# A change to a kernel

A Trainium2 kernel in raw Bass. Each change is traced through the code before it is run; then its result is given, and at the end why.

## The inputs

From the reference program:

~~~python
D_MODEL = 1024
BATCH = 1
SEQ = 512
DEPTH = 1
CHUNK = 64
HEAD_DIM = 64
CONV_GROUPS = 8
CONV_DIM = CONV_GROUPS * HEAD_DIM
RWKV_HEADS = 8
RWKV_DIM = RWKV_HEADS * HEAD_DIM
MIX_DIM = CONV_DIM + RWKV_DIM
CONV_K = 3
DECAY_RANK = 64
ICLR_RANK = 64
GATE_RANK = 160
D_FF = 2816
RWKV_COLS = 3 * RWKV_DIM + DECAY_RANK + ICLR_RANK + GATE_RANK
IN_COLS = 3 * CONV_DIM + RWKV_COLS
RMS_EPS = 1e-6
GN_EPS = HEAD_DIM * 1e-5
DEPTH_2 = 2
Q_BLOCK = 128
EPS = 1e-6
GLA_HEADS = 4
GLA_DK = 64
GLA_DV = 128
GLA_RANK = 16
GLA_TAU = 16.0
DSA_HEADS = 4
DSA_HD = 128
IDX_HEADS = 8
IDX_HD = 64
TOPK_MAX = 256
DIFF_HEADS = 4
DIFF_HD = 64
BR_W = 512
N_BRANCH = 3
N_IN = int(sum(SIZES))
SPLIT_AT = [int(s) for s in np.cumsum(SIZES)[:-1]]
F32 = jnp.float32
_drawn_inputs = setup_inputs
def setup_inputs(seed=0):
    out = dict(first_inputs(seed))
    for name, value in second_inputs(seed + 1).items():
        if name != "x":
            out[name + "_2"] = value
    return out
def setup_inputs(seed=0):
    import zlib
    import numpy as np
    out = dict(_drawn_inputs(seed))
    spreads = {}
    factors = {'w2': 2.688,
     'a0': 2.822,
     'k_k': 5.236,
     'k_a': 4.63,
     'lnx_w': 5.042,
     'lnx_b': 7.663,
     'post_mix_g': 2.888,
     'pre_ffn_g': 2.881,
     'ffn_conv_b': 4.502,
     'post_ffn_g': 4.039,
     'norm_g_2': 3.809,
     'gla_ba_2': 3.949,
     'gla_norm_g_2': 8.0,
     'dsa_qn_g_2': 8.0,
     'dsa_kn_g_2': 8.0,
     'diff_qn_g_2': 8.0,
     'diff_kn_g_2': 8.0,
     'diff_lq1_2': 4.373,
     'diff_lk1_2': 8.0,
     'diff_lq2_2': 3.369,
     'diff_lk2_2': 8.0}
    for name, (base, spread) in spreads.items():
        noise = np.random.default_rng([zlib.crc32(name.encode()), seed]).standard_normal(out[name].shape)
        drawn = base * np.exp(spread * noise) if base else spread * noise
        out[name] = __import__('jax').numpy.asarray(drawn.astype(out[name].dtype))
    for name, factor in factors.items():
        out[name] = (out[name] * factor).astype(out[name].dtype)
    return out
~~~

## The kernel

This version passes the check below. Parts that the changes do not touch are left out, as marked.

~~~python
import concourse.bass as bass
from concourse import mybir
F32 = mybir.dt.float32
F32R = mybir.dt.float32r
ALU = mybir.AluOpType
ACT = mybir.ActivationFunctionType
AX_X = mybir.AxisListType.X
P = 128
T = 512
D = 1024
TT = T // P
KT = D // P
RMS_EPS = 1e-6
BASE = 16544
PW = 256
# ... lines 16 to 28 left out
    at, out = 0, {}
# ... lines 30 to 42 left out
        self.k0 = k0
# ... lines 44 to 58 left out
    def key(self, step):
        return step if self.stage is None or step[0] in SHARED else (self.stage, step)
    def counted(self, step):
        self.n += 1
        step = self.key(step)
        assert step not in self.steps.found, step
        self.steps.found[step] = (self.name, self.n)
# ... lines 66 to 72 left out
    def at(self, step):
        known = self.steps.known
        return known.found[self.key(step)][1] if known else 0
# ... lines 76 to 81 left out
    def so_far(self):
        return self.n if self.steps.known else 0
    def wait_ge(self, sem, value):
        if self.covered.get(sem.name, 0) < value:
            self.covered[sem.name] = value
            self.eng.wait_ge(sem, value)
# ... lines 88 to 92 left out
        at = [start]
# ... lines 94 to 102 left out
    take, at = area(BASE)
# ... lines 104 to 126 left out
    take, at = area(m.arena)
# ... lines 128 to 150 left out
    m.S = take("state", [P, 2, JT, CK])
# ... lines 152 to 157 left out
    take, at = area(shared)
# ... lines 159 to 182 left out
    take, at = area(m.low_at)
# ... lines 184 to 188 left out
    take, at = area(shared)
    bt_at = at[0]
    m.BT = [take("b_tokens0", [P, JT, P])]
    m.KT = take("k_tokens", [P, JT, P])
# ... lines 193 to 200 left out
    take, at = area(m.low_at)
# ... lines 202 to 214 left out
    take, at = area(m.APR_at)
# ... lines 216 to 226 left out
    take, at = area(m.arena)
# ... lines 228 to 233 left out
    take, at = area(m.arena)
# ... lines 235 to 304 left out
    for half in range(2):
# ... lines 306 to 317 left out
    for half in range(2):
# ... lines 319 to 352 left out
    def key(self, step, *t):
        return ("seam", self.name, step) + t
    def bank(self, t, q):
        return 2 * t + q if self.post is not None else 4 + 2 * (t % 2) + q
def whole(m, t):
    return m.PS[:, 2 * t:2 * t + 2, :].rearrange("p a b -> p (a b)")
def row_sum(act, m, seam, t, src, k, step):
# ... lines 360 to 363 left out
    act.eng.activation(m.stat[:, k + 1, t:t + 1], m.stat[:, k, t:t + 1], ACT.Sqrt, bias=m.eps[:, 0:1],
                       scale=1.0 / D).then_inc(act.done, 1)
# ... lines 366 to 391 left out
def post_add(dve, m, seam, t):
# ... lines 393 to 402 left out
    dve.eng.tensor_tensor(seam.x[:, t, :], seam.x[:, t, :], seam.out[:, :], ALU.add).then_inc(dve.done, 1)
    dve.counted(seam.key("x", t))
def half_add(dve, m, seam, t):
    dve.wait_ge(dve.done, dve.so_far())
    dve.wait_ge(dve.sems["pe"], dve.at(seam.key("out", t)))
    dve.eng.tensor_tensor(seam.x[:, t, 2 * PW:D], m.PS[:, t, :], seam.x[:, t, 2 * PW:D], ALU.add).then_inc(dve.done, 1)
# ... lines 409 to 436 left out
        last = pe.eng.matmul(out[q, :], m.ind[:, kind, q], x[:, j, :], start=begin, stop=end, skip_group_check=True)
# ... lines 438 to 460 left out
class Banks:
    def __init__(self, pe):
        self.pe, self.reader = pe, {}
    def use(self, bank, reader):
        if bank in self.reader:
            owner, value = self.reader[bank]
            self.pe.wait_ge(self.pe.sems[owner], value)
        known = self.pe.steps.known
        self.reader[bank] = known.found[self.pe.key(reader)] if known else ("pe", 0)
def turn(pe, m, banks, step, bank, reader, blocks, rows=P, at=0):
    banks.use(bank, reader)
    m.bank[pe.key(step)] = bank
    for i, b in enumerate(blocks):
        n = b.shape[1]
        last = pe.eng.transpose(m.PS[0:n, bank, rows * i:rows * i + rows], b, m.ident[at:at + rows, at:at + rows])
# ... lines 476 to 483 left out
def mixer(m, A, done, sems, seam):
    pe_done, act_done, dve_done, pool_done = (done[n] for n in ("pe", "act", "dve", "pool"))
    PS = m.PS
# ... lines 487 to 490 left out
    panels += [(w_in, c + PW * i, PW) for i in range(2) for c in (0, 2 * BR, BR)]
    NPROJ = len(panels)
    CONV = 8
    fill_steps = filler(CONV + 1, 10)
    panels += [(w_out, 0, PW) for i in range(4)]
# ... lines 496 to 510 left out
    def bank(p, i):
        return i if p >= CONV else 2 * (p % 2) + i
    def tok(s):
        return slice(CK * s, CK * s + CK)
# ... lines 515 to 528 left out
    def sync(E):
        sp = E.eng
        for t in range(TT):
            sp.dma_start(m.x1[:, t, :], A["x"][0, P * t:P * t + P, :]).then_inc(x_loaded[t], 16)
            E.moved(("x first", t), f"x_loaded{t}", 1)
        for p in range(NP):
            src, c, w = panels[p]
            s = src.rearrange("(k q) n -> q k n", q=P)
            if p == 1:
                sp.dma_start(m.w1[:, :, :], s[:, :, c:c + w]).then_inc(w1_loaded, 16)
# ... lines 539 to 543 left out
            if p < NPROJ:
                for k in (0, 4):
                    sp.dma_start(view(m.raw, p)[:, k:k + 4, :], s[:, k:k + 4, c:c + w]).then_inc(w_loaded[g % 2], 16)
            else:
                k0, c = JT * ((p - NPROJ) // 2), T * ((p - NPROJ) % 2)
                for k in (0, 2):
                    sp.dma_start(view(m.raw, p)[:, k:k + 2, :], s[:, k0 + k:k0 + k + 2, c:c + T]).then_inc(
                        w_loaded[g % 2], 16)
            E.moved(("w raw", g), f"w_loaded{g % 2}", 2)
            if p == NP - 1:
# ... lines 554 to 556 left out
                for i in range(2):
# ... lines 558 to 560 left out
                    for h in range(2):
                        sp.dma_start(m.first_up[i][0][:, :].rearrange("p (k n) -> p k n", k=KT)[:, :, P * h:P * h + P],
# ... lines 563 to 565 left out
                for t in range(TT):
                    sp.dma_start(m.x[:, t, :], A["x"][0, P * t:P * t + P, :]).then_inc(x_loaded[t], 16)
                    E.moved(("x again", t), f"x_loaded{t}", 1)
                sp.dma_start(seam.post[:, :], A["post_mix_g"].partition_broadcast(P)).then_inc(gain_loaded, 16)
                sp.dma_start(seam.pre[:, :], A["pre_ffn_g"].partition_broadcast(P)).then_inc(gain_loaded, 16)
# ... lines 571 to 574 left out
    def tensor(E, banks):
        pe = E.eng
        aux = [0]
        def aux_bank(reader):
            b = 4 + aux[0] % 4
            aux[0] += 1
            banks.use(b, reader)
# ... lines 582 to 591 left out
        def panel(p, only=None):
            E.wait_ge(*E.point(("w lo", p)))
            H, L = view(m.wh, p), view(m.wl, p)
            for i in range((panels[p][2] + P - 1) // P):
# ... lines 596 to 598 left out
                b, c = 2 * (p % 2) + i, slice(P * i, P * i + n)
                banks.use(b, ("evac", p, i))
                project(E, m, (lambda k: H[:, k, c], lambda k: L[:, k, c]),
# ... lines 602 to 605 left out
        def gates():
# ... lines 607 to 609 left out
            for j in range(JT):
                r = slice(RS * j, RS * j + RS)
# ... lines 612 to 617 left out
        for j in range(4):
            banks.use(4 + j, ("n1", "lo", j))
# ... lines 620 to 631 left out
        c0 = slice(0, P), slice(P, 2 * P)
        for i in range(2):
            banks.use(i, ("evac", 0, i))
        banks.use(2, ("evac", 1, 0))
# ... lines 636 to 678 left out
        panel(3, only=1)
        panel(4, only=0)
# ... lines 681 to 684 left out
        panel(4, only=1)
        panel(5, only=0)
# ... lines 687 to 693 left out
        panel(5, only=1)
# ... lines 695 to 699 left out
        panel(CONV, only=0)
# ... lines 701 to 703 left out
        panel(CONV, only=1)
# ... lines 705 to 707 left out
        def y_mean(t, b):
            E.wait_ge(dve_done, E.at(("y", 2 * t + 1)))
            banks.use(b, ("y centred", t))
# ... lines 711 to 713 left out
        def y_sums(t, b):
            E.wait_ge(act_done, E.at(("y sq", t)))
            banks.use(b, ("y var", t))
# ... lines 717 to 719 left out
        def y_spread(t, b):
            E.wait_ge(dve_done, E.at(("y rstd", t)))
            E.wait_ge(act_done, E.at(("spread rows", JT - 1)))
            banks.use(b, ("y scaled", t))
# ... lines 724 to 730 left out
        def fill(slot):
# ... lines 732 to 735 left out
            for p, i, k in steps:
                if k == 0:
                    E.wait_ge(*E.point(("w lo", p)))
                    banks.use(bank(p, i), ("evac", p, i))
                c = slice(P * i, P * i + P)
                H, L = view(m.wh, p), view(m.wl, p)
                last = project(E, m, (lambda q: H[:, q, c], lambda q: L[:, q, c]),
                               (lambda q: m.hH[:, q, :], lambda q: m.hL[:, q, :]), PS[:, bank(p, i), :], ks=[k])
# ... lines 744 to 752 left out
        def out_part(q, t, ks):
            p, tt, k0 = NPROJ + q, slice(P * t, P * t + P), JT * (q // 2)
            H, L = view(m.wh, p), view(m.wl, p)
            return project(E, m, (lambda k: m.hH[:, k, tt], lambda k: m.hL[:, k, tt]),
                           (lambda k: H[:, k - k0, :], lambda k: L[:, k - k0, :]), PS[:, 2 * t + q % 2, :],
                           ks=[k0 + k for k in ks])
        def out_mm(q, t):
            E.wait_ge(dve_done, E.at(("mix lo", q // 2, t)))
            if q < 2:
                banks.use(2 * t + q, seam.key("post out", t))
# ... lines 763 to 775 left out
        def scores_ab(c, b):
            for e in range(2):
                banks.use(b + e, ("AB", c))
# ... lines 779 to 791 left out
        def scores_1(c, b):
            for e in range(2):
                banks.use(b + e, ("RB", c))
# ... lines 795 to 801 left out
        def scores_23(c, b):
            for e in range(2):
                banks.use(b + e, ("RK", c))
# ... lines 805 to 814 left out
        def turn_x(c, l):
            b = 6 + c % 2
            banks.use(b, ("XT", c, l))
# ... lines 818 to 823 left out
        def level(u, l, b):
# ... lines 825 to 828 left out
            for d in range(2):
                banks.use(b + d, ("T", u, l))
# ... lines 831 to 837 left out
        def update(u, l, b):
            E.wait_ge(dve_done, E.at(("T", u, l)))
            for e in range(2):
                banks.use(b + e, ("X", u, l))
# ... lines 842 to 850 left out
        def kav(c):
            E.wait_ge(dve_done, E.at(("AK", c)))
            E.wait_ge(act_done, E.at(("v tokens", c)))
            banks.use(KR, ("y state", 2 * c + 1, 1))
            banks.use(KR + 1, ("rhs", 2 * c + 1))
# ... lines 856 to 879 left out
        def values(c):
# ... lines 881 to 883 left out
            for d in range(2):
                banks.use(SB + d, ("y", 2 * c + d))
# ... lines 886 to 897 left out
        def state_sa(s):
# ... lines 899 to 901 left out
            for e in range(2):
                banks.use(TB + e, ("sa", s))
# ... lines 904 to 925 left out
        for before in [("prep", j) for j in range(JT)]:
# ... lines 927 to 999 left out
    def scalar(E):
# ... lines 1001 to 1017 left out
        def root(g):
            E.wait_ge(act_done, E.so_far())
            act.activation(m.stat[:, 1, 2 * g:2 * g + 2], m.stat[:, 0, 2 * g:2 * g + 2], ACT.Sqrt, bias=m.eps[:, 0:1],
                           scale=1.0 / D).then_inc(act_done, 1)
# ... lines 1022 to 1032 left out
        half = KT * PW // 2
# ... lines 1034 to 1175 left out
        def mix_hi(kind, part, t0, t1):
            tt, src = slice(P * t0, P * t1), (m.ya, m.yT)[kind]
# ... lines 1178 to 1195 left out
        def spread_rows():
# ... lines 1197 to 1202 left out
            for j in range(JT):
                q = slice(RS * j, RS * j + RS)
# ... lines 1205 to 1246 left out
        def hi_halves(ended):
            for p in ended:
                for part in range(2):
                    split_hi_half(E, m, p + 2, KT * PW, part)
# ... lines 1251 to 1254 left out
        split_hi_half(E, m, 10, KT * PW, 0)
# ... lines 1256 to 1258 left out
        split_hi_half(E, m, 10, KT * PW, 1)
        for l in range(1, LEVELS + 1):
# ... lines 1261 to 1264 left out
            if l >= LEVELS - 1:
                split_hi_half(E, m, 11, KT * PW, l - LEVELS + 1)
# ... lines 1267 to 1296 left out
        split_hi_half(E, m, NPROJ + 1, KT * PW, 0)
        y_root(TT - 2)
        split_hi_half(E, m, NPROJ + 1, KT * PW, 1)
# ... lines 1300 to 1303 left out
        split_hi_halves(E, m, NPROJ + 2, KT * PW)
# ... lines 1305 to 1307 left out
        split_hi_halves(E, m, NPROJ + 3, KT * PW)
        seam_table(E, m, seam)
    def vector(E):
# ... lines 1311 to 1313 left out
        dve.tensor_tensor_reduce(m.xn1[:, 1, :], m.x1[:, 1, :], m.x1[:, 1, :], 1.0, 0.0, ALU.mult, ALU.add,
# ... lines 1315 to 1319 left out
        for g in range(2):
# ... lines 1321 to 1325 left out
            for step, c in (("xn a", slice(0, D // 2)), ("xn", slice(D // 2, D))):
# ... lines 1327 to 1332 left out
        half = KT * PW // 2
# ... lines 1334 to 1339 left out
        def first_lo(h):
            c = slice(half * h, half * h + half)
# ... lines 1342 to 1361 left out
        dve.tensor_scalar(m.omm[:, 0:mus], m.pcol[:, ROW["mu_r"]:ROW["w0"]], -1.0, 1.0, ALU.mult,
                          ALU.add).then_inc(dve_done, 1)
        E.counted("1 - mu")
        dve.tensor_scalar(m.omm[:, 16:20], m.pcol[:, ROW["k_a"]:ROW["k_a"] + 4], -1.0, 1.0, ALU.mult,
                          ALU.add).then_inc(dve_done, 1)
# ... lines 1367 to 1369 left out
        def shifted(n):
            nonlocal z
            for _ in range(n):
# ... lines 1373 to 1375 left out
                dve.scalar_tensor_tensor(dst, PS[0:rows, bank(p, i), :],
                                         m.omm[0:rows, mu - ROW["mu_r"]:mu - ROW["mu_r"] + 1],
                                         m.zs[0:rows, z % 2, 0:T], ALU.mult, ALU.add).then_inc(dve_done, 1)
# ... lines 1379 to 1387 left out
        def k_scale(j):
            E.wait_ge(dve_done, E.so_far())
            E.wait_ge(act_done, E.at(("a", j)))
            dve.tensor_scalar(m.vq[:, 0, :], m.BK[:, 0, j, :], col("k_a", j), m.omm[:, 16 + j:17 + j], ALU.mult,
                              ALU.add).then_inc(dve_done, 1)
# ... lines 1393 to 1401 left out
        def decay_sum(j):
            E.wait_ge(act_done, E.at(("wsig", j)))
            for c in range(TT):
                dve.tensor_tensor_scan(m.Gx[:, c, 1:P + 1], m.onesP[:, :], m.bv[:, j, P * c:P * c + P], 0.0,
                                       ALU.mult, ALU.add).then_inc(dve_done, 1)
# ... lines 1407 to 1508 left out
        def tap(p, i, k):
# ... lines 1510 to 1514 left out
            else:
                n = 2 - k
                ins = dve.scalar_tensor_tensor(cv[:, n:T], cu[:, 0:T - n], w, cv[:, n:T], ALU.mult, ALU.add)
# ... lines 1518 to 1530 left out
        def bonus_gated(j):
            E.wait_ge(dve_done, E.so_far())
            E.wait_ge(act_done, E.at(("gate out", j)))
            dve.scalar_tensor_tensor(m.bv[:, j, :], m.bv[:, j, :], col("lnx_b", j), m.gate[:, j, :], ALU.add,
                                     ALU.mult).then_inc(dve_done, 1)
            E.counted(("bonus gated", j))
        def y_centred(t):
            E.wait_ge(dve_done, E.so_far())
            E.wait_ge(pe_done, E.at(("y mean", t)))
            dve.scalar_tensor_tensor(y_tile(t), by_tile("y mean", t), -1.0 / 64, y_tile(t), ALU.mult,
                                     ALU.add).then_inc(dve_done, 1)
# ... lines 1542 to 1548 left out
        def y_var(t):
            E.wait_ge(dve_done, E.so_far())
            E.wait_ge(pe_done, E.at(("y ss", t)))
            dve.tensor_scalar(m.rn2[:, :], PS[:, m.bank[E.key(("y ss", t))], 0:P], 1.0 / 64, GN_EPS, ALU.mult,
                              ALU.add).then_inc(dve_done, 1)
# ... lines 1554 to 1572 left out
        def y_mix(t):
            E.wait_ge(dve_done, E.so_far())
            dve.tensor_tensor(y_tile(t), y_tile(t), m.bv[:, :, P * t:P * t + P], ALU.add).then_inc(dve_done, 1)
# ... lines 1576 to 1579 left out
        def mix_lo(kind, part, t0, t1, tiles):
            tt, src = slice(P * t0, P * t1), (m.ya, m.yT)[kind]
            k = slice(JT * kind, JT * kind + JT)
# ... lines 1583 to 1589 left out
        def ready(slot):
            for p, i, k in fill_steps[slot]:
# ... lines 1592 to 1594 left out
                if (i, k) in LO_AT:
                    split_lo_part(E, m, p + 1, KT * PW, LO_AT.index((i, k)), 4)
# ... lines 1597 to 1620 left out
        def first_level(c, b):
# ... lines 1622 to 1632 left out
            dve.tensor_tensor(m.X[u][:, JT * i:JT * i + JT, :, 0:CK:2],
                              m.Ti[u][:, :, i, :, :].rearrange("p e j n -> p j e n"),
                              bass.AP(tensor=id2.tensor, offset=id2.offset, ap=[id2.ap[0], [0, JT], [0, 2], id2.ap[1]]),
                              ALU.add).then_inc(dve_done, 1)
# ... lines 1637 to 1661 left out
        def update(u, l, b):
# ... lines 1663 to 1666 left out
            dve.tensor_tensor(x, PS[:, b:b + 2, 0:256].rearrange("p e (a n i) -> p a e n i", a=2 * JT, i=i), x,
                              ALU.add).then_inc(dve_done, 1)
# ... lines 1669 to 1675 left out
        def state_next(s):
            E.wait_ge(dve_done, E.so_far())
            E.wait_ge(pe_done, E.at(("state mm", s)))
            dve.tensor_tensor(m.stmp[:, :, :], PS[:, SB + s % 2, 0:256].rearrange("p (j n) -> p j n", j=JT),
                              m.S[:, s % 2, :, :], ALU.add).then_inc(dve_done, 1)
            E.counted(("S add", s))
# ... lines 1682 to 1686 left out
        def y_out(s):
# ... lines 1688 to 1691 left out
            dve.tensor_tensor(y, PS[:, SB + s % 2, 256:512].rearrange("p (j n) -> p j n", j=JT), y,
                              ALU.add).then_inc(dve_done, 1)
# ... lines 1694 to 1741 left out
        split_lo_part(E, m, NPROJ + 1, KT * PW, 0, 4)
        split_lo_part(E, m, NPROJ + 1, KT * PW, 1, 4)
        y_rstd(TT - 2)
        y_centred(TT - 1)
        split_lo_part(E, m, NPROJ + 1, KT * PW, 2, 4)
        split_lo_part(E, m, NPROJ + 1, KT * PW, 3, 4)
# ... lines 1748 to 1754 left out
        split_lo_halves(E, m, NPROJ + 2, KT * PW)
# ... lines 1756 to 1758 left out
        split_lo_halves(E, m, NPROJ + 3, KT * PW)
# ... lines 1760 to 1762 left out
def ffn(m, A, done, sems, seam, after, base):
    pe_done, act_done, dve_done, pool_done = (done[n] for n in ("pe", "act", "dve", "pool"))
    PS = m.PS
# ... lines 1766 to 1775 left out
    def sync(E):
        sp = E.eng
        up = w_up.rearrange("(k q) n -> q k n", q=P)
        for p in range(2, FT):
            E.wait_ge(*E.point(("w lo", base + p - (4 if p < 4 else 2))))
            for i in range(2):
                c = DFF * i + P * p
                sp.dma_start(up_view(m.raw, p % 2)[:, :, P * i:P * i + P],
                             up[:, :, c:c + P]).then_inc(w_loaded[p % 2], 16)
            E.moved(("w raw", base + p), f"w_loaded{p % 2}", 2)
        for kk in range(DN):
            E.wait_ge(*E.point(("w lo", down_base + kk - 2)))
            for i in range(2):
                r = 2 * P * kk + P * i
                sp.dma_start(dn_view(m.raw, kk % 2)[:, i, :], w_down[r:r + P, :]).then_inc(w_loaded[kk % 2], 16)
            E.moved(("w raw", down_base + kk), f"w_loaded{kk % 2}", 2)
            if kk == 8:
                E.wait_ge(dve_done, E.at(("g lo", 5)))
                sp.dma_start(after.post[:, :], A["post_ffn_g"].partition_broadcast(P)).then_inc(gain_loaded, 16)
                E.moved(after.key("post loaded"), "gain_loaded", 1)
                sp.dma_start(after.pre[:, :], A["norm_g_2"][0:1, :].partition_broadcast(P)).then_inc(gain_loaded, 16)
                E.moved(after.key("pre loaded"), "gain_loaded", 1)
# ... lines 1798 to 1807 left out
    def tensor(E, banks):
        pe = E.eng
        def up(p, i, tt, last):
            H, L = up_view(m.wh, p % 2), up_view(m.wl, p % 2)
            if p < 2:
                H, L = (m.first_up[p][n][:, :].rearrange("p (k n) -> p k n", k=KT) for n in (1, 2))
            c, b = slice(P * i, P * i + P), 2 * (p % 2) + i
            if tt.start == 0:
                banks.use(b, ("conv", p, i))
            ins = project(E, m, (lambda k: H[:, k, c], lambda k: L[:, k, c]),
# ... lines 1818 to 1823 left out
        for half in range(2):
            for q in range(2):
                E.wait_ge(dve_done, E.at(seam.key("lo", 2 * half + q, 1)))
            tt = slice(PW * half, PW * half + PW)
# ... lines 1828 to 1834 left out
        for p in range(2, FT):
            E.wait_ge(dve_done, E.at(("w lo", base + p)))
            for i in range(2):
                up(p, i, slice(0, T), True)
        def down(kk, t, k):
            H, L = dn_view(m.wh, kk % 2), dn_view(m.wl, kk % 2)
            tt = slice(P * t, P * t + P)
            for n in range(2):
                cc = slice(T * n, T * n + T)
                if kk == 0 and k == 0:
                    banks.use(2 * t + n, after.key("post out", t))
                for i, (g, w) in enumerate(((m.gH, H), (m.gL, H), (m.gH, L))):
# ... lines 1847 to 1860 left out
        for kk, t in ((A0, 0), (A0, 1), (B0, 0), (B0, 1), (A0, 2), (A0, 3), (B0, 2), (B0, 3)):
# ... lines 1862 to 1868 left out
            if kk == B0:
                E.alias(after.key("out", t), ("dn mm", kk, t))
            if (kk, t) == (B0, 2):
                seam_turn(E, m, banks, after, 0)
                seam_turn(E, m, banks, after, 1)
    def scalar(E):
# ... lines 1875 to 1919 left out
        seam_table(E, m, after)
    def vector(E):
# ... lines 1922 to 1935 left out
        for p in range(FT):
            for h in range(2):
# ... lines 1938 to 1945 left out
                dve.tensor_scalar(c, z, tap[2], bias, ALU.mult, ALU.add).then_inc(dve_done, 1)
                E.counted(("tap2", p, h))
                E.wait_ge(dve_done, E.so_far())
                dve.scalar_tensor_tensor(c[:, 1:T], z[:, 0:T - 1], tap[1], c[:, 1:T], ALU.mult, ALU.add).then_inc(dve_done, 1)
                E.counted(("tap1", p, h))
                E.wait_ge(dve_done, E.so_far())
                dve.scalar_tensor_tensor(c[:, 2:T], z[:, 0:T - 2], tap[0], c[:, 2:T], ALU.mult, ALU.add).then_inc(dve_done, 1)
# ... lines 1953 to 1975 left out
_WIDTHS = (("gq", 256), ("gk", 256), ("gv", 512), ("ga", 16), ("gz", 512), ("bq", 512), ("bk", 512), ("bv", 512),
           ("iq", 512), ("ik", 64), ("iw", 8), ("bz", 512), ("cq", 512), ("ck", 512), ("cv", 512), ("cz", 512),
           ("gate", 3 * D))
# ... lines 1979 to 1990 left out
def lay_out_layers(nc, m):
    at = [m.arena]
# ... lines 1993 to 2010 left out
    m.pre3 = take("layer_gain3", [P, D], over=yh)
    m.junk3 = take("layer_squares", [P, D], over=yh + 4 * KB)
    m.xt3 = take("x_tile3", [P, 2, D], over=yh + 8 * KB)
# ... lines 2014 to 2050 left out
    at[0], end = m.fcol_at, at[0]
# ... lines 2052 to 2060 left out
def layer(m, A, out, done, sems, l, base, seam, after):
    pe_done, act_done, dve_done, pool_done = (done[n] for n in ("pe", "act", "dve", "pool"))
    PS = m.PS
    w_loaded = sems("w_loaded0"), sems("w_loaded1")
    first_loaded = [sems(f"first_loaded{i}") for i in range(3)]
    rows_loaded, small_loaded, gain_loaded, stored = (sems(n) for n in ("rows_loaded", "small_loaded", "gain_loaded", "stored"))
    panels = []
    def add(name, pieces, kt=KT, tokens=False, k0=0):
        panels.append(Panel(name, pieces, kt, tokens, k0))
        return len(panels) - 1
    def full(name, n):
        return [add(name, [("w_in_2", COL[name] + PW * i, PW)]) for i in range(n)]
    def token_pair(name, src, c):
        return [add(name, [(src, c, 2 * PW)], kt=KT // 2, tokens=True, k0=k0) for k0 in (0, KT // 2)]
    gk = [add("gk", [("w_in_2", COL["gk"], PW)], tokens=True)]
    lows = add("low", [("w_in_2", COL["ik"], 64), ("w_in_2", COL["ga"], RANK), ("w_in_2", COL["iw"], IH)])
# ... lines 2077 to 2079 left out
    def merge(b):
        first = len(panels)
        for r in range(4):
            add("gate", [("w_in_2", COL["gate"] + D * b + PW * r, PW)])
            add("br", [(b, PW * r, PW)], kt=4)
# ... lines 2085 to 2089 left out
    outs = token_pair("out", "w_out_2", 0) + token_pair("out", "w_out_2", 2 * PW)
    NP = len(panels)
    pairs = {a: a + 1 for a in (gv[0], cv[0], bv[0], outs[0], outs[2])}
# ... lines 2093 to 2107 left out
    def order(p):
        first = p if p in pairs else p - 1
        return (0, 1, 2, 3) if first % 2 == 0 else (2, 3, 0, 1)
    def final(p):
        if p in wide:
            return order(p)[-1]
        return 0 if len(tiles(p)) == 1 else 1
    def bank(p, i):
        if p in gv:
            return (2, 3, 6, 7)[i]
        if p in wide:
            return 4 + i if outs[0] <= p <= outs[1] else i
        if p == gk[0]:
            return 4 * i
        if p == lows:
            return 1
        if p in iq:
            return 2 + i if p == iq[0] else i
        if mergeA <= p < mergeA + 8 or mergeC <= p < mergeC + 8:
            return i
        return 2 * (p % 2) + i
# ... lines 2129 to 2135 left out
    def queries(p):
        return slice(P, T) if p in iq else slice(0, T)
# ... lines 2138 to 2154 left out
        at = P * sum(range(2, i + 1))
# ... lines 2156 to 2160 left out
    def sync(E):
        sp = E.eng
        def rows_in():
# ... lines 2164 to 2170 left out
            for r, n, c, src in rows:
                sp.dma_start(m.lrow[r:r + n, c:c + src.shape[1]], src).then_inc(rows_loaded, 16)
            E.moved("rows", "rows_loaded", len(rows))
            for i, n in enumerate(("diff_lq1_2", "diff_lk1_2", "diff_lq2_2", "diff_lk2_2")):
                sp.dma_start(m.lam_in[:, i, :], A[n][l:l + 1, :].partition_broadcast(P)).then_inc(small_loaded, 16)
            if l == 0:
                E.wait_ge(pool_done, E.at("low ones"))
            for t in range(TT):
                r = RS * t
                sp.dma_start(m.wa2[r:r + RANK, :], A["gla_wa2_2"][l, :, :]).then_inc(small_loaded, 16)
                sp.dma_start(m.wa2[r + LOWS:r + LOWS + 1, :], A["gla_ba_2"][l:l + 1, :]).then_inc(small_loaded, 16)
            E.moved("small", "small_loaded", 4 + 2 * TT)
        for p in (0, 2, 1, *range(3, NP)):
# ... lines 2184 to 2195 left out
            pieces, kt, k0 = panels[p].pieces, panels[p].kt, panels[p].k0
            ks = kt if len(pieces) > 1 else kt // 2
            for src, c, w in pieces:
                for k in range(0, kt, ks):
                    if src in (0, 1, 2):
                        s = A["w_br_2"][l, src, P * k:P * (k + ks), c:c + w]
                    else:
                        s = A[src][l, P * (k0 + k):P * (k0 + k + ks), c:c + w]
                    sp.dma_start(v[:, k:k + ks, at:at + w],
                                 s.rearrange("(k q) n -> q k n", q=P)).then_inc(loaded, 16)
                    n += 1
                at += w
            E.moved(("w raw", base + p), name, n)
            if p == 1:
                if l:
                    E.wait_ge(pe_done, E.before(l - 1, ("spv", NU - 1)))
                rows_in()
            if p == NP - 1 and after:
                E.wait_ge(pe_done, E.at(("Lpanel", mergeB + 7, 1)))
# ... lines 2215 to 2224 stand in the diff
            ins.then_inc(pool_done, 1)
            E.counted(name)
            E.wait_ge(pool_done, E.at(name))
        if l == 0:
            E.wait_ge(pe_done, E.before(None, ("y mean", TT - 1)))
            E.wait_ge(dve_done, E.before(None, ("conv", FT - 1, 1)))
            step(pool.memset(m.wa2[:, :], 0.0), "low zeros")
            step(pool.memset(m.lw[:, :], 1.0), "low ones")
            step(pool.affine_select(out=m.later[:, :], in_=m.later[:, :], compare_op=ALU.is_gt, fill=0.0, base=0,
                                    pattern=[[-1, P]], channel_multiplier=1), "later 3")
            for i in range(2):
                step(pool.memset(m.lamc[:, i, 0:1], LAMBDA[i]), ("lambda 0", i))
                step(pool.memset(m.lamc[:, i, 1:2], 1.0 - LAMBDA[i]), ("lambda 1", i))
    def tensor(E, banks):
        pe = E.eng
        def start(step, b, reader):
            banks.use(b, reader)
            m.bank[E.key(step)] = b
            return PS[:, b, :]
        def panel(p, only=None, half=None):
            a = panels[p]
            E.wait_ge(*E.point(("w lo", base + p)))
            H, W = hi_view(p), lo_view(p)
            ts = queries(p) if half is None else slice(PW * half, PW * half + PW)
            for i in range(len(tiles(p))):
# ... lines 2250 to 2252 left out
                if half != 1:
                    banks.use(b, ("Levac", p, i))
                n = tiles(p)[i]
                c = slice(P * i, P * i + n)
                x = (m.yH, m.yL) if a.name == "br" else (m.hH, m.hL)
                last = project(E, m, (lambda k: H[:, k, c], lambda k: W[:, k, c]),
# ... lines 2259 to 2262 left out
                E.counted(("Lpanel", p, i))
                if i == final(p):
                    E.alias(("w used", base + p), ("Lpanel", p, i))
        def key_tokens(t):
            p, i = gk[0], t // 2
            E.wait_ge(*E.point(("w lo", base + p)))
            if t % 2 == 0:
                banks.use(bank(p, i), ("Levac", p, i))
            H, W = hi_view(p), lo_view(p)
            tt = slice(P * t, P * t + P)
            last = project(E, m, (lambda k: m.hH[:, k, tt], lambda k: m.hL[:, k, tt]),
                           (lambda k: H[:, k, :], lambda k: W[:, k, :]),
                           PS[:, bank(p, i), PW * (t % 2):PW * (t % 2) + PW])
            if t % 2:
                last.then_inc(pe_done, 1)
# ... lines 2278 to 2290 stand in the diff
                if only is not None and t not in only:
                    continue
                if p in pairs:
                    banks.use(bank(p, t), ("Levac", pairs[p], t))
                for k in range(KT // 2):
                    last = tokens_part(p, t, k)
                last.then_inc(pe_done, 1)
                E.counted(("Lpanel", p, t))
                if t == order(p)[-1]:
                    E.alias(("w used", base + p), ("Lpanel", p, t))
        def first_out():
            p = outs[0]
            E.wait_ge(dve_done, E.at(("w lo", base + p)))
            for t in order(p):
                banks.use(bank(p, t), ("Levac", pairs[p], t))
            for k in range(KT // 2):
                E.wait_ge(dve_done, E.at(("merged lo", k)))
                for t in order(p):
                    last = tokens_part(p, t, k)
                    if k == KT // 2 - 1:
                        last.then_inc(pe_done, 1)
                        E.counted(("Lpanel", p, t))
            E.alias(("w used", base + p), ("Lpanel", p, t))
            for k in range(KT // 2, KT):
                E.wait_ge(dve_done, E.at(("merged lo", k)))
        def index_dots(n):
            i, first = batches[n]
            E.wait_ge(dve_done, E.at(("Levac", iq[first // 4], 1)))
            vis = P * (i + 1)
            for h in (first, first + 2):
                n = idx.index((i, h))
                o = [start(("dots", n + e), 4 + (n + e) % 4, ("relu", n + e)) for e in range(2)]
                for q, (x, k) in enumerate(((m.iqH, m.ikH), (m.iqH, m.ikL), (m.iqL, m.ikH))):
                    for e in range(2):
                        r = slice(64 * e, 64 * e + 64)
# ... lines 2326 to 2338 left out
        def diff_logits(u):
            h, i = units[u]
            vis = P * (i + 1)
            for c in range(2):
                r = slice(64 * c, 64 * c + 64)
# ... lines 2344 to 2368 left out
        for half in range(2):
# ... lines 2370 to 2395 left out
        for t in range(TT):
            banks.use(z_banks[t], ("la", t // 2))
        for t in range(TT):
            r = slice(RS * t, RS * t + RS)
# ... lines 2400 to 2420 left out
        E.wait_ge(act_done, E.at(("Levac", gv[1], TT - 1)))
        E.wait_ge(dve_done, E.at(("kd", 1)))
        for f in range(2):
            for g in range(2):
                o = start(("u", f, g), 4 + 2 * f + g, ("S", f, CH - 2 + g))
                r = slice(64 * g, 64 * g + 64)
# ... lines 2427 to 2448 left out
        E.wait_ge(act_done, E.at(("Levac", gq[0], 1)))
        for f in range(2):
            o = [start(("o", 2 * f + e), 4 + 2 * f + e, ("gla sq", 2 * f + e)) for e in range(2)]
            E.wait_ge(dve_done, E.at(("S", f, CH - 1)))
            for c in range(CH):
                cc = slice(64 * c, 64 * c + 64)
                for e in range(2):
                    r = slice(64 * e, 64 * e + 64)
# ... lines 2457 to 2476 left out
        E.wait_ge(act_done, E.at(("Levac", cv[1], order(cv[1])[-1])))
        diff_logits(0)
        diff_logits(1)
        panel(mergeA, only=0)
# ... lines 2481 to 2509 left out
        E.wait_ge(act_done, E.at(("Levac", bv[1], order(bv[1])[-1])))
        dsa_logits(0)
        dsa_logits(1)
        panel(mergeC, only=0)
# ... lines 2514 to 2519 left out
                if u + 1 == 2:
                    E.wait_ge(dve_done, E.at(("diff lo", NH - 1)))
                panel(mergeC + (u + 1) // 2, only=(u + 1) % 2)
            if u == NU - 2:
                turn_probs(u + 1, "s")
            values(u, "s")
        panel(mergeB)
        E.wait_ge(dve_done, E.at(("dsa lo", NH - 1)))
        for p in range(mergeB + 1, mergeB + 8):
            panel(p)
        first_out()
        token_panel(outs[1])
# ... lines 2532 to 2538 stand in the diff
            E.counted(("Lpanel", p, t))
# ... lines 2540 to 2551 stand in the diff
            if p < NP:
                E.wait_ge(*E.point(("w raw", base + p)))
                E.wait_ge(act_done, E.so_far())
                E.wait_ge(pe_done, E.at(("w used", slot_user(p))))
                act.activation(m.wh[:, (base + p) % 2, 0:size(p)], m.raw[:, (base + p) % 2, 0:size(p)],
                               ACT.Copy).then_inc(act_done, 1)
                E.counted(("w hi", base + p))
        def evac(p, i):
            if p in by_dve or i >= (2 if panels[p].tokens else len(tiles(p))):
                return
            b = bank(p, i)
            E.wait_ge(act_done, E.so_far())
            E.wait_ge(pe_done, E.at(("Lpanel", p, i)))
# ... lines 2565 to 2582 left out
            E.counted("low rows" if p == lows else ("query hi", p, i) if p in iq else ("Levac", p, i))
# ... lines 2584 to 2643 left out
        def gate(p, i):
            E.wait_ge(act_done, E.so_far())
            E.wait_ge(pe_done, E.at(("Lpanel", p, i)))
# ... lines 2647 to 2653 left out
            E.counted(("Levac", p, i))
# ... lines 2655 to 2660 left out
        def token_evac(p, only=None):
            for t in order(p):
# ... lines 2663 to 2665 left out
                E.wait_ge(pe_done, E.at(("Lpanel", p, t)))
                act.activation(tokdst[p][:, t, :], PS[:, bank(p, t), :], ACT.Copy).then_inc(act_done, 1)
                E.counted(("Levac", p, t))
# ... lines 2669 to 2767 left out
        for n in range(4):
            square("diff sq", n, m.Q[:, n, :], "gla ss", ("Levac", cq[n // 2], n % 2))
        step(ck[1])
        for n in range(4):
            square("diff sq", 4 + n, m.K[:, n, :], "diff ss q", ("Levac", ck[n // 2], n % 2))
# ... lines 2773 to 2805 left out
        for n in range(4):
            square("dsa sq", n, m.Q[:, n, :], "dout ss", ("Levac", bq[n // 2], n % 2))
# ... lines 2808 to 2810 left out
        for n in range(4):
            square("dsa sq", 4 + n, m.K[:, n, :], "dsa ss q", ("Levac", bk[n // 2], n % 2))
# ... lines 2813 to 2837 left out
        E.wait_ge(pe_done, E.at(("Lpanel", mergeC + 7, 1)))
# ... lines 2839 to 2851 left out
        split_hi_halves(E, m, base + outs[0], size(outs[0]))
        for j in range(KT - 2):
            merged_hi(j)
        high(outs[1])
        merged_hi(KT - 2)
        merged_hi(KT - 1)
        high(outs[2])
        high(outs[3])
        if after:
            seam_table(E, m, after)
    def vector(E):
# ... lines 2863 to 2866 left out
        def evac(p, i):
            if p in by_dve:
                E.wait_ge(dve_done, E.so_far())
                E.wait_ge(pe_done, E.at(("Lpanel", p, i)))
# ... lines 2871 to 2874 left out
                E.counted(("Levac", p, i))
# ... lines 2876 to 2879 left out
        def key_lo():
            E.wait_ge(dve_done, E.so_far())
            E.wait_ge(act_done, E.at("low rows"))
            for half in range(2):
                dve.tensor_tensor(m.ikL[64 * half:64 * half + 64, :], PS[0:64, bank(lows, 0), :],
                                  m.ikH[0:64, :].bitcast(F32), ALU.subtract).then_inc(dve_done, 1)
                E.counted(("Levac", lows, 0) if half else "ik lo")
        def query_lo(p):
            for i in range(2):
# ... lines 2889 to 2893 left out
                E.counted(("Levac", p, i))
        def scores(batch):
            i, first = batches[batch]
            vis = P * (i + 1)
            for h in range(first, first + IH // 2):
# ... lines 2899 to 2904 left out
                else:
                    ins = dve.scalar_tensor_tensor(s, r, w, s, ALU.mult, ALU.add)
# ... lines 2907 to 2943 left out
        def softmax_max(u, pf):
# ... lines 2945 to 2963 left out
            else:
# ... lines 2965 to 2967 left out
                ins = dve.tensor_tensor_reduce(m.Px[:, u % 2, 0, 0:vis], PS[:, 4 + u % 2, 0:vis], score(i),
                                               1.0, -3e38, ALU.add, ALU.max, st[:, 0:1])
# ... lines 2970 to 2976 left out
        def softmax_norm(u, pf):
# ... lines 2978 to 2985 left out
            if pf == "d":
# ... lines 2987 to 2989 left out
                dve.scalar_tensor_tensor(p0, p0, st[:, 6:7], p1, ALU.mult, ALU.add).then_inc(dve_done, 1)
# ... lines 2991 to 2993 left out
        def gated(p, i):
# ... lines 2995 to 2998 left out
            E.wait_ge(pe_done, E.at(("Lpanel", p, i)))
            E.wait_ge(act_done, E.at(("Levac", p - 1, i)))
            dve.scalar_tensor_tensor(s, s, 1.0, PS[:, bank(p, i), :], ALU.add, ALU.mult).then_inc(dve_done, 1)
            E.counted(("Levac", p, i))
# ... lines 3003 to 3005 left out
            else:
                ins = dve.scalar_tensor_tensor(g, s, 0.5, g, ALU.mult, ALU.add)
# ... lines 3008 to 3054 left out
        dve.tensor_reduce(m.lam[:, 0:2], m.lamt[:, :, :], AX_X, ALU.add).then_inc(dve_done, 1)
# ... lines 3056 to 3079 left out
        E.wait_ge(act_done, E.at(("Levac", gk[0], 1)))
# ... lines 3081 to 3088 left out
        for c in range(CH):
            for f in range(2):
# ... lines 3091 to 3095 left out
                else:
                    ins = dve.scalar_tensor_tensor(m.St[:, f, c, :], m.St[:, f, c - 1, :], m.dec[:, f, c:c + 1], u,
                                                   ALU.mult, ALU.add)
# ... lines 3099 to 3235 left out
        split_lo_halves(E, m, base + outs[0], size(outs[0]))
        for j in range(KT - 2):
            merged_lo(j)
        for i in range(2):
            gated(mergeB + 7, i)
        merged_lo(KT - 2)
        merged_lo(KT - 1)
        low(outs[1])
        low(outs[2])
        low(outs[3])
        for t in order(outs[1]):
            E.wait_ge(dve_done, E.so_far())
            E.wait_ge(pe_done, E.at(("Lpanel", outs[1], t)))
# ... lines 3249 to 3260 stand in the diff
    lay_out_layers(nc, m)
    m.PS = nc.alloc_psum_tensor("psum", [P, 8, T], F32)
    m.bank = {}
    made = {}
    def sems(name):
        if name not in made:
            made[name] = nc.alloc_semaphore(name)
        return made[name]
    for n in ("pe", "act", "dve", "pool"):
        made[n] = nc.alloc_semaphore(f"{n}_done")
    to_ffn = Seam("ffn", m.x, m.xt1, m.junk1, m.pre1, m.post1, m.out1)
    to_first = Seam("first", m.x, m.xt2, m.junk2, m.pre2, m.post2, m.out2)
# ... lines 3273 to 3276 left out
    with nc.Block() as block:
        @block.sync
        def _(sp):
            E = Engine(steps, "sp", sp, made)
# ... lines 3281 to 3307 left out
def kernel(**inputs):
# ... lines 3309 to 3312 left out
    def write(known):
# ... lines 3314 to 3319 left out
        out = nc.dram_tensor("out_0_dram", (1, T, D), _mybir.dt.float32, kind="ExternalOutput").ap()
# ... lines 3321 to 3327 left out
~~~

## The check

Each version is built for the chip and then run in the instruction-level simulator with its race detector on. The run must end, and the outputs must be finite and agree with the reference within bounds. A version can fail by a data race, a semaphore race, a deadlock, NaN or inf, wrong values, a read of memory that it has not written, or a refusal by the build. The simulator fills memory that was never written with NaN and refuses most reads of bytes that still belong to an earlier tile.

## Change 1, to the kernel above

~~~diff
--- before.py
+++ after.py
@@ -2215,10 +2215,18 @@
                 sp.dma_start(after.pre[:, :], A["norm_g_2"][l + 1:l + 2, :].partition_broadcast(P)).then_inc(gain_loaded, 16)
                 E.moved(after.key("pre loaded"), "gain_loaded", 1)
         if not after:
-            for t in range(TT):
+            for t in order(outs[1]):
+                E.wait_ge(dve_done, E.at(("Levac", outs[1], t)))
+                sp.dma_start(out[0, P * t:P * t + P, 0:2 * PW], m.x[:, t, 0:2 * PW]).then_inc(stored, 16)
+            for t in range(TT - 1):
                 E.wait_ge(dve_done, E.at(("x", t)))
-                sp.dma_start(out[0, P * t:P * t + P, :], m.x[:, t, :]).then_inc(stored, 16)
-            sp.wait_ge(stored, 16 * TT)
+                sp.dma_start(out[0, P * t:P * t + P, 2 * PW:D], m.x[:, t, 2 * PW:D]).then_inc(stored, 16)
+            t = TT - 1
+            for half in range(2):
+                c = 2 * PW + PW * half
+                E.wait_ge(dve_done, E.at(("x half", half)))
+                sp.dma_start(out[0, P * t:P * t + P, c:c + PW], m.x[:, t, c:c + PW]).then_inc(stored, 16)
+            sp.wait_ge(stored, 16 * (2 * TT + 1))
     def gpsimd(E):
         pool = E.eng
         def step(ins, name):
@@ -2278,13 +2286,13 @@
                 E.counted(("Lpanel", p, i))
                 if i == final(p):
                     E.alias(("w used", base + p), ("Lpanel", p, i))
-        def tokens_part(p, t, k):
+        def tokens_part(p, t, k, cols=slice(0, 2 * PW)):
             a = panels[p]
             H, W = hi_view(p), lo_view(p)
             tt = slice(P * t, P * t + P)
             return project(E, m, (lambda j: m.hH[:, j, tt], lambda j: m.hL[:, j, tt]),
-                           (lambda j: H[:, j - a.k0, :], lambda j: W[:, j - a.k0, :]),
-                           PS[:, bank(p, t), :], ks=[a.k0 + k])
+                           (lambda j: H[:, j - a.k0, cols], lambda j: W[:, j - a.k0, cols]),
+                           PS[:, bank(p, t), cols], ks=[a.k0 + k])
         def token_panel(p, only=None):
             E.wait_ge(*E.point(("w lo", base + p)))
             for t in order(p):
@@ -2532,7 +2540,7 @@
         def last_part(p, t):
             E.wait_ge(dve_done, E.at(("w lo", base + p)))
             if p in pairs:
-                banks.use(t, after.key("x", t) if after else ("x", t))
+                banks.use(t, after.key("x", t) if after else ("x", t) if t < TT - 1 else ("x half", 1))
             for k in range(KT // 2):
                 last = tokens_part(p, t, k)
             last.then_inc(pe_done, 1)
@@ -2540,12 +2548,21 @@
             if t == TT - 1:
                 E.alias(("w used", base + p), ("Lpanel", p, t))
         a, b = outs[2], outs[3]
-        for p, t in ((a, 0), (a, 1), (b, 0), (b, 1), (a, 2), (a, 3), (b, 2), (b, 3)):
+        last_tile = [(b, 3)] if after else []
+        for p, t in [(a, 0), (a, 1), (b, 0), (b, 1), (a, 2), (a, 3), (b, 2)] + last_tile:
             last_part(p, t)
             if p == b and after:
                 E.alias(after.key("out", t), ("Lpanel", p, t))
             if p == a and t >= 2 and after:
                 seam_turn(E, m, banks, after, t - 2)
+        if not after:
+            t = TT - 1
+            for half in range(2):
+                cols = slice(PW * half, PW * half + PW)
+                for k in range(KT // 2):
+                    last = tokens_part(b, t, k, cols)
+                last.then_inc(pe_done, 1)
+                E.counted(("Lpanel", b, t, half))
     def scalar(E):
         act = E.eng
         def high(p):
@@ -3249,12 +3266,19 @@
             x = m.x[:, t, 0:2 * PW]
             dve.tensor_tensor(x, PS[:, bank(outs[1], t), :], x, ALU.add).then_inc(dve_done, 1)
             E.counted(("Levac", outs[1], t))
-        for t in range(0 if after else TT):
-            E.wait_ge(dve_done, E.so_far())
-            E.wait_ge(pe_done, E.at(("Lpanel", outs[3], t)))
-            x = m.x[:, t, 2 * PW:D]
-            dve.tensor_tensor(x, PS[:, t, :], x, ALU.add).then_inc(dve_done, 1)
-            E.counted(("x", t))
+        if not after:
+            for t in range(TT - 1):
+                E.wait_ge(dve_done, E.so_far())
+                E.wait_ge(pe_done, E.at(("Lpanel", outs[3], t)))
+                x = m.x[:, t, 2 * PW:D]
+                dve.tensor_tensor(x, PS[:, t, :], x, ALU.add).then_inc(dve_done, 1)
+                E.counted(("x", t))
+            t = TT - 1
+            for half in range(2):
+                E.wait_ge(pe_done, E.at(("Lpanel", outs[3], t, half)))
+                x = m.x[:, t, 2 * PW + PW * half:2 * PW + PW * half + PW]
+                dve.tensor_tensor(x, PS[:, t, PW * half:PW * half + PW], x, ALU.add).then_inc(dve_done, 1)
+                E.counted(("x half", half))
     return sync, gpsimd, tensor, scalar, vector
 def program(nc, A, out, steps):
     m = lay_out(nc, A)
~~~

### Trace

1. Hunks in order.
 - `sync`, last layer only: four stores of `m.x[:, t, 0:512]`, three of `m.x[:, t, 512:1024]`, two 256-column stores of tile 3; `stored` awaited at `16 * (2 * TT + 1)`.
 - `tokens_part`: new `cols` on the moving operand and on the PSUM output.
 - `last_part`: the reader named for bank 3 becomes `("x half", 1)` without a seam.
 - PE tail: `(b, 3)` leaves the tuple when there is no `after`; two halves of 256 columns follow, with marks `("Lpanel", b, 3, half)`.
 - DVE tail: tiles 0 to 2 as before; tile 3 as two adds, marks `("x half", half)`.

2. Does the store count agree? The loops issue 4, then 3 (`range(TT - 1)`), then 2 stores: 9. The wait is 16 × (8 + 1) = 144 = 9 × 16. All nine raise one semaphore and only the full total is awaited, so partial increments from different DMAs cannot satisfy it early. Closed by `sp.wait_ge(stored, 16 * (2 * TT + 1))`.

3. Are the stored bytes final? Columns 0:512 of tile t receive their out-projection in `x = m.x[:, t, 0:2 * PW]`, marked `("Levac", outs[1], t)`; SP waits for that mark. The later adds touch 512:1024, which is disjoint. Tiles 0, 1, 2 wait for `("x", t)`. Tile 3 waits for `("x half", 0)` before 512:768 and `("x half", 1)` before 768:1024. The DRAM destinations tile the rows and columns without overlap. SP and DVE both walk `order(outs[1])`, and `covered` only skips waits already met at a higher count. No race there.

4. Can SP block something it must still feed? The new waits come after the panel loop `for p in (0, 2, 1, *range(3, NP))`, so all weight loads are already issued. DVE needs PE, and PE needs split weights; neither needs a store. No cycle arises from the new waits.

5. Is every mark defined once? PE counts `("Lpanel", b, 3, 0)` and `("Lpanel", b, 3, 1)`; DVE counts `("x half", 0)` and `("x half", 1)`. The removed names in the last layer are `("x", 3)`, `("Lpanel", outs[3], 3)` and the alias `("w used", base + outs[3])`. The printed readers of the first two are replaced. The alias serves a later panel in the same weight slot; `high` stops at `p < NP`, and the last layer has none after it. `slot_user` is left out, but no printed line asks for the missing alias. The conditional in `banks.use` parses as `after.key(...)` if `after`, else a choice on t, giving `("x", 0)`, `("x", 1)`, `("x", 2)`, `("x half", 1)`.

6. Are the operands legal? `tokens_part` users are panels of width `2 * PW` = 512, so the default slice equals the old `:`. A half has moving columns 0:256 or 256:512 and output `PS[:, 3, 0:256]` or `PS[:, 3, 256:512]`, both inside one 2 KiB bank. The bank is `i` for `outs[2]` and `outs[3]`, since `4 + i` holds only for `outs[0] <= p <= outs[1]`. The DVE add has one PSUM input and one SBUF input.

7. Does accumulation survive the split? Panel `a` = `outs[2]` has k0 = 0 and opens bank 3 over 512 columns in `last_part(a, 3)`. Panel `b` = `outs[3]` has k0 = 4, so its halves call k = 4, 5, 6, 7. `project` is left out; its start condition is not visible, but the old `last_part(b, 3)` called it with the same k values and needed accumulation onto `a`. By the Trainium skill's page on PSUM, a matmul without `first_mm` adds where the bit is set, column by column, and a last mark has no effect. Half 1 therefore adds onto its own columns after half 0. Values hold.

8. Are the inputs of the halves ready? The halves do not repeat the `("w lo", base + p)` wait, but `last_part(b, 0)` executed it earlier on PE, and `first_out` waited for every `("merged lo", k)` up to 7. The bank was freed through `banks.use(3, ...)` in `last_part(a, 3)`. Closed.

9. Does DVE need its dropped `so_far` wait? Half 0 writes x columns 512:768 and half 1 writes 768:1024, so the two adds share no bytes. The tile 2 iteration just before waits on all DVE work counted so far, which covers earlier writers of `m.x[:, 3, :]`. Not a hazard.

10. What orders PE's half 1 against DVE's half 0? PE order: four `tokens_part` calls into `PS[:, 3, 0:256]`, then `last.then_inc(pe_done, 1)`, then at once four calls into `PS[:, 3, 256:512]`, with no wait between. DVE at half 0 waits only for `("Lpanel", outs[3], 3, 0)`, then reads `PS[:, t, 0:256]`, bank 3. DVE's wait for half 1 comes after that read is issued, and PE never waits for `("x half", 0)`.

11. Do disjoint columns save it? The Trainium skill's PSUM page says not: a TensorE write and a VectorE read in one bank × 32-partition quadrant collide even at disjoint columns of the bank, the hardware does not arbitrate, and colliding reads mostly return wrong data. Both accesses span all 128 partitions, so every quadrant is shared.

12. Is overlap real in time? Half 1 is four k steps, each with several split products of 256 columns; even four matmuls at 256 / 2.4 take over 400 ns, and at three products each over 1.2 µs. The DVE read of 256 fp32 starts shortly after half 0's increment, while half 1 streams. Overlap is the expected schedule, being the purpose of the split. The previous form had one matmul group for tile 3 and a full-bank read after it, so PE was out of bank 3 by then.

13. Do the other tiles collide? Tiles 0, 1 and 2 sit in banks 0, 1 and 2; DVE reads each after its complete `b` group, and later PE work is in other banks. Bank 3's reads for half 1 come after the last matmul. Only the pair of step 10 is unordered.

14. Weighing: counts, names, stores and accumulation hold. The single fault is in bank 3: PE writes columns 256:512 while DVE reads columns 0:256, with no semaphore between them. The check counts PSUM bank conflicts among data races, so this is the expected first failure. The remaining doubt is whether the detector works by bank or only by bytes; by bytes the two regions are disjoint and the version would pass.

Verdict before the run: it fails with a data race (chance of passing: 30 in 100).

### Result

The version failed with a data race.

~~~text
PsumBankConflict: PSUM bank conflict (core 0): DVE READ(psum) and the earlier PE WRITE(psum) both use PSUM bank 3, partitions 0-31, and nothing orders them: the earlier instruction is PE instruction #9759 and engine DVE is only synchronized with PE instructions through #9747.
Prior Instruction I-11341 :  PE Matmult out=[dt.float32@psum_set+1792:[[4096, 128], [1, 256]]] in=[dt.float32r@w_hi_50_set+1792:[[4096, 128], [1, 256]], dt.float32r@h_lo_53_set+3968:[[4096, 128], [1, 128]]] start_tensor_calc=False stop_tensor_calc=True tile_size=(128, 128) tile_position=(0, 0)  update:S[pe_done]++1
Current Instruction I-18043 : DVE TensorTensor wait:S[pe_done]>=861 out=[dt.float32@x_tokens_55_set+3584:[[4096, 128], [1, 256]]] in=[dt.float32@psum_set+1536:[[4096, 128], [1, 256]], dt.float32@x_tokens_55_set+3584:[[4096, 128], [1, 256]]] op=AluOpType.add  update:S[dve_done]++1
~~~

## Trying a fix

Steps 10 and 11 found this. PE #9759 ends half 1's twelve matmuls, at 1792 = 3·512 + 256; DVE reads at 1536 and is ordered only through #9747, half 0's last. The halves need separate banks, including panel `a`'s share; a wait would stall the overlap.

~~~diff
--- before.py
+++ after.py
@@ -2287,5 +2287,5 @@
                 if i == final(p):
                     E.alias(("w used", base + p), ("Lpanel", p, i))
-        def tokens_part(p, t, k, cols=slice(0, 2 * PW)):
+        def tokens_part(p, t, k, cols=slice(0, 2 * PW), shift=0):
             a = panels[p]
             H, W = hi_view(p), lo_view(p)
@@ -2293,5 +2293,5 @@
             return project(E, m, (lambda j: m.hH[:, j, tt], lambda j: m.hL[:, j, tt]),
                            (lambda j: H[:, j - a.k0, cols], lambda j: W[:, j - a.k0, cols]),
-                           PS[:, bank(p, t), cols], ks=[a.k0 + k])
+                           PS[:, bank(p, t) + shift, cols], ks=[a.k0 + k])
         def token_panel(p, only=None):
             E.wait_ge(*E.point(("w lo", base + p)))
@@ -2541,7 +2541,13 @@
             E.wait_ge(dve_done, E.at(("w lo", base + p)))
             if p in pairs:
-                banks.use(t, after.key("x", t) if after else ("x", t) if t < TT - 1 else ("x half", 1))
+                banks.use(t, after.key("x", t) if after else ("x", t) if t < TT - 1 else ("x half", 0))
+                if t == TT - 1 and not after:
+                    banks.use(t + TT, ("x half", 1))
             for k in range(KT // 2):
-                last = tokens_part(p, t, k)
+                if after or t < TT - 1:
+                    last = tokens_part(p, t, k)
+                else:
+                    for half in range(2):
+                        last = tokens_part(p, t, k, slice(PW * half, PW * half + PW), TT * half)
             last.then_inc(pe_done, 1)
             E.counted(("Lpanel", p, t))
@@ -2561,5 +2567,5 @@
                 cols = slice(PW * half, PW * half + PW)
                 for k in range(KT // 2):
-                    last = tokens_part(b, t, k, cols)
+                    last = tokens_part(b, t, k, cols, TT * half)
                 last.then_inc(pe_done, 1)
                 E.counted(("Lpanel", b, t, half))
@@ -3278,5 +3284,5 @@
                 E.wait_ge(pe_done, E.at(("Lpanel", outs[3], t, half)))
                 x = m.x[:, t, 2 * PW + PW * half:2 * PW + PW * half + PW]
-                dve.tensor_tensor(x, PS[:, t, PW * half:PW * half + PW], x, ALU.add).then_inc(dve_done, 1)
+                dve.tensor_tensor(x, PS[:, t + TT * half, PW * half:PW * half + PW], x, ALU.add).then_inc(dve_done, 1)
                 E.counted(("x half", half))
     return sync, gpsimd, tensor, scalar, vector
~~~

Half 0 stays in bank 3 and half 1 accumulates wholly in bank 7, so DVE's first read and PE's later writes use different banks. `banks.use(7, ...)` waits for `("Levac", outs[1], 3)`, which needs no later PE work, so no cycle arises. Column offsets and `Lpanel` marks stay. The risk is the left-out `project`: its start flag must follow k alone, so that bank 7 opens at k = 0. The old use across panels suggests that it does. Chance of passing: 90 in 100.

The patched version passed the check.

The pass confirms that separate banks remove the conflict and that the sums in banks 3 and 7 agree with the reference. The patched version was not run on a chip. It cures the fault and keeps the halves, the overlap and the stores. It gives up bank 7 and splits panel `a`'s tile 3 into 256-column matmuls, which now wait for `("Levac", outs[1], 3)`. The forecast inferred `project`'s start flag from outside its left-out lines.

## Why change 1 failed

The Trainium skill's PSUM page decides the case: two engines may not use one PSUM bank × quadrant unless something orders them, even at different columns. Before the change, DVE's add for tile 3 waited for `("Lpanel", outs[3], t)`, after which PE wrote no more to that bank. On a chip an overlap raises `PSUM_COLLISION`, status 1004, and colliding reads mostly return wrong data. This kernel on a chip: not run.

The trace in hindsight. Step 10 found the unordered pair and step 11 supplied the bank rule that decided it; both hold. Recounted: nine stores give 144 = 9 × 16; 4 × 256 / 2.4 is about 427 ns, and three products give 1280 ns, as step 12 says. The failing run settles the doubt in step 14: the detector works by bank, since the named columns are disjoint. The gap of 12 instructions agrees with three products in each of four k steps. Steps 5 and 7 rested partly on `slot_user` and `project`, both left out. The patched version keeps the marks, the stores and their count and passes, which supports steps 2, 3 and 5. It opens each half of tile 3 with its own 256-column matmuls, so the form that step 7 weighs, a 512-column opening followed by halves in the same bank, was not tested for its values. No second fault showed.

To carry over. When a matmul output is split by columns so that its evacuation starts early, check whether the parts share a PSUM bank. If they do, either order the first part's read against the next part's writes, although the columns are disjoint, or give each part its own bank from the first matmul of its accumulation.
